# A change to a kernel

A Trainium2 kernel in raw Bass. Each change is traced through the code before it is run; then its result is given, and at the end why.

## The inputs

From the reference program:

~~~python
D_MODEL = 1024
BATCH = 1
SEQ = 512
DEPTH = 2
CTX_LEN = 256
GRID_W = 64
Q_BLOCK = 128
ROPE_THETA = 10000.0
EPS = 1e-6
F_GROUPS = 4
F_GROUP_DIM = 128
F_WIDTH = F_GROUPS * F_GROUP_DIM
MLA_HEADS = 8
MLA_Q_RANK = 256
MLA_KV_RANK = 256
MLA_NOPE_DIM = 64
MLA_ROPE_DIM = 32
MLA_QK_DIM = MLA_NOPE_DIM + MLA_ROPE_DIM
MLA_V_DIM = 64
MLA_WIDTH = MLA_HEADS * MLA_V_DIM
GQA_HEADS = 8
GQA_KV_HEADS = 2
GQA_GROUP = GQA_HEADS // GQA_KV_HEADS
GQA_HEAD_DIM = 64
GQA_WIDTH = GQA_HEADS * GQA_HEAD_DIM
GQA_KV_WIDTH = GQA_KV_HEADS * GQA_HEAD_DIM
N_BRANCHES = 3
D_FF = 4 * D_MODEL
N_MOD = 6
KV_COLS = MLA_KV_RANK + MLA_ROPE_DIM + 2 * GQA_KV_WIDTH
KV_SPLITS = (MLA_KV_RANK, MLA_KV_RANK + MLA_ROPE_DIM, MLA_KV_RANK + MLA_ROPE_DIM + GQA_KV_WIDTH)
REST_SPLITS = (F_WIDTH, F_WIDTH + MLA_Q_RANK, F_WIDTH + MLA_Q_RANK + GQA_WIDTH)
IN_COLS = KV_COLS + F_WIDTH + MLA_Q_RANK + GQA_WIDTH + N_BRANCHES * D_MODEL
HEAD_DIM = 64
N_A_LAYERS = DEPTH // 2
MEM_HEADS = 4
def setup_inputs(seed=0):
    out = dict(first_inputs(seed))
    for name, value in second_inputs(seed + 1).items():
        if name != "x":
            out[name + "_2"] = value
    return out
def setup_inputs(seed=0):
    import zlib
    import numpy as np
    out = dict(_drawn_inputs(seed))
    spreads = {}
    factors = {'ctx': 7.273,
     'b_ada': 4.072,
     'b_gate': 8.0,
     'mla_q_g': 8.0,
     'mla_kv_g': 8.0,
     'w_uq': 6.29,
     'w_uk': 6.879,
     'gqa_q_g': 8.0,
     'gqa_k_g': 8.0,
     'a_norm_2': 3.991,
     'a_q_norm_2': 8.0,
     'a_k_norm_2': 7.757,
     'a_lambda_q1_2': 3.689,
     'a_subln_2': 7.095,
     'kv_norm_2': 8.0,
     'b_norm_2': 8.0,
     'mem_norm_2': 8.0,
     'mem_q_norm_2': 8.0,
     'mem_k_norm_2': 8.0}
    for name, (base, spread) in spreads.items():
        noise = np.random.default_rng([zlib.crc32(name.encode()), seed]).standard_normal(out[name].shape)
        drawn = base * np.exp(spread * noise) if base else spread * noise
        out[name] = __import__('jax').numpy.asarray(drawn.astype(out[name].dtype))
    for name, factor in factors.items():
        out[name] = (out[name] * factor).astype(out[name].dtype)
    return out
~~~

## The kernel

This version passes the check below. Parts that the changes do not touch are left out, as marked.

~~~python
from collections import namedtuple
from contextlib import ExitStack, contextmanager
import itertools
from math import sqrt
import numpy as np
import concourse.bass as bass
from concourse import mybir
F32 = mybir.dt.float32
F32R = mybir.dt.float32r
I32 = mybir.dt.int32
ALU = mybir.AluOpType
ACT = mybir.ActivationFunctionType
AX_X = mybir.AxisListType.X
ds = bass.ds
P = 128
D = 1024
KD = D // P
S, M = 512, 256
T = S + M
# ... lines 20 to 52 left out
        self.sem, self.n = sem, 0
class Chain:
    def __init__(self, sem):
        self.sem, self.base, self.k = sem, 0, 0
    def link(self, eng, ins):
        self.k += 1
        ins.then_inc(self.sem, 1)
        eng.wait_ge(self.sem, self.base + self.k)
# ... lines 61 to 78 left out
def build(nc, A, out):
    ctx = ExitStack()
    with ctx:
# ... lines 82 to 89 left out
        def signal(name):
            return Signal(ctx.enter_context(nc.semaphore(name)))
# ... lines 92 to 97 left out
        HT = placed("HT", KD, T)
        ring = [placed(f"ring{s}", SLOT) for s in range(SLOTS)]
        U = placed("U", 34128)
# ... lines 101 to 119 left out
        MIX = view(0, KD, T)
# ... lines 121 to 128 left out
        GB_ROWS = view(at_ft, 2, D)
# ... lines 130 to 138 left out
        HT_LO = rounded_view("ht_lo", "HT", 0, KD, T)
# ... lines 140 to 153 left out
        turn_taken = signal("turn_taken")
        hi_ready = signal("hi_ready")
# ... lines 156 to 158 left out
        hi_back = signal("hi_back")
        scales_ready = signal("scales_ready")
        wo_loaded = signal("wo_loaded")
# ... lines 162 to 167 stand in the diff
        bias_loaded = signal("bias_loaded")
        sil_ready = signal("sil_ready")
        bias_turned = signal("bias_turned")
# ... lines 171 to 204 left out
        dve_chain = Chain(ctx.enter_context(nc.semaphore("dve_chain")))
# ... lines 206 to 219 left out
        def split_operand(src, hi, lo, n):
            with block() as b:
                @b.scalar
                def _(act):
                    for k in range(KD):
                        act.activation(hi[:, k, 0:n], src[:, k, 0:n], ACT.Copy).then_inc(act_done.sem, 1)
# ... lines 226 to 244 left out
        def gemm(G, mms, evac, depth, split=None, join=True, ready=None, loads=None, macs=None, behind=None, between=None):
            n, parts, issue = streams[at_stream[0]]
            at_stream[0] += 1
            with block(join) as b:
# ... lines 249 to 266 left out
                def _(pe):
                    def body(i):
                        for s in range(SLOTS):
                            pe.wait_ge(ring_full[s].sem, i * (16 * parts) + ring_full[s].n + 16 * parts)
                            for g in range(G):
# ... lines 272 to 278 left out
                                for m, (bank, cols, pairs) in enumerate(mms(s, g, (s * G + g) % depth)):
                                    for k, (lhsT, rhs) in enumerate(pairs):
# ... lines 281 to 285 left out
                                        if piece is not None:
# ... lines 287 to 292 left out
                if split:
# ... lines 294 to 296 left out
                    def splitter(eng):
                        def body(i):
                            for s in range(SLOTS):
                                if name[s] is None:
# ... lines 301 to 303 left out
                                for q in range(pieces):
                                    piece = slice(q * cols[s] // pieces, (q + 1) * cols[s] // pieces)
                                    w, h = ring[s][:, piece], hi[s][:, piece]
                                    if scale[s] is not None:
# ... lines 308 to 374 left out
        def ada_first():
            with block(False) as b:
# ... lines 377 to 385 left out
                def _(dve):
                    dve.wait_ge(bias_turned.sem, 1)
                    turned = ps[:, 7, 0:DEPTH * 6 * KD].rearrange("p (l j) -> p l j", l=DEPTH)
                    for c in range(2):
                        for part in range(6):
                            js = slice(part * KD, (part + 1) * KD)
                            last = dve.tensor_scalar(modc[:, :, js, c], turned[:, :, js], float(part % 3 == 1), None, ALU.add)
# ... lines 393 to 402 left out
            with block(False) as b:
# ... lines 404 to 410 left out
                def _(dve):
                    dve.wait_ge(mod_turned.sem, 1)
                    m = modc[:, 0, 0:2 * KD, :]
                    dve.tensor_tensor(m, m, ps[:, 7, 0:4 * KD].rearrange("p (a b) -> p a b", b=2),
                                      ALU.add).then_inc(mod_ready.sem, 1)
# ... lines 416 to 418 left out
        class Macs:
            done = 0
            def __init__(self, units, conds, bank, first=0):
                self.units, self.conds, self.bank, self.first = units, conds, bank, first
# ... lines 423 to 427 left out
            def unit(self, slot_index):
                u = slot_index - self.first
# ... lines 430 to 436 left out
            def sp(self, sp, slot_index):
# ... lines 438 to 441 left out
                if u is not None:
                    for q in (2, 3):
                        self.load(sp, u, q)
                if self.unit(slot_index - 1) is not None:
                    self.store(sp, self.unit(slot_index - 1))
                if u is not None:
# ... lines 448 to 464 left out
            def pieces(self, dve, slot_index, q0, q1):
                u = self.unit(slot_index)
                if u is None:
                    return
                for q in range(q0, q1):
# ... lines 470 to 474 left out
                    for i in range(2):
                        for c in range(self.conds):
# ... lines 477 to 479 left out
                            else:
                                ins = dve.scalar_tensor_tensor(acc, w, by, acc, ALU.mult, ALU.add)
# ... lines 482 to 485 left out
            def pe(self, pe, slot_index):
                u = self.unit(slot_index)
                if u is None:
# ... lines 489 to 500 left out
            def take(self, dve, slot_index):
                u = self.unit(slot_index)
                if u is None:
# ... lines 504 to 506 left out
                if part % 3 == 2:
                    dve.wait_ge(mac_bias.sem, 32 * (self.row_base + self.rows[u + 1]))
                    dve.tensor_tensor(MAC_ROW[0:2, :], ps[0:2, self.bank, :], MAC_ROW[0:2, :], ALU.add).then_inc(mac_taken.sem, 1)
                else:
# ... lines 511 to 513 left out
                    dve.tensor_tensor(m, m, sums, ALU.add).then_inc(mac_taken.sem, 1)
# ... lines 515 to 528 left out
        RSTD = stat[:, 44:50]
# ... lines 530 to 538 left out
        def inverse_root(dve, v, n):
# ... lines 540 to 543 left out
            dve_chain.link(dve, dve.tensor_scalar(half, half, -0.5, 1.5, ALU.mult, ALU.add))
            dve_chain.link(dve, dve.tensor_tensor(v, r, half, ALU.mult))
        Pass = namedtuple("Pass", "xn turned taken hi ht var root")
        def tile_pass(nt, roots):
            p = Pass(xn_ready.n, turn_done.n, turn_taken.n, hi_ready.n, ht_ready.n, var_ready.n, root_ready.n)
            for sg in (xn_ready, turn_done, turn_taken, hi_ready, ht_ready):
# ... lines 550 to 553 left out
        def spread(dve, p, t, eps, j, square=False):
            r, half, v = ROOT[:, t:t + 1], stat[:, 336 + t:337 + t], RSTD[:, t:t + 1]
            stats(dve, [t])
            spread_of = MV[:, t, 1:2]
            if square:
                mean = MV[:, t, 0:1]
                dve_chain.link(dve, dve.tensor_scalar(v, mean, mean, spread_of, ALU.mult, ALU.add))
                spread_of = v
            dve.tensor_scalar(v, spread_of, eps, None, ALU.add).then_inc(var_ready.sem, 1)
# ... lines 563 to 565 left out
            dve_chain.link(dve, dve.tensor_scalar(half, half, -0.5, 1.5, ALU.mult, ALU.add))
            dve_chain.link(dve, dve.tensor_scalar(v, half, r, None, ALU.mult))
        def root(act, p, t, j):
            act.wait_ge(var_ready.sem, p.var + j + 1)
            act.activation(ROOT[:, t:t + 1], RSTD[:, t:t + 1], ACT.Sqrt).then_inc(root_ready.sem, 1)
# ... lines 571 to 577 stand in the diff
                pe.wait_ge(turn_taken.sem, p.taken + n - 1)
            for k in range(KD):
                last = pe.transpose(ps[:, bank + k // 4, k % 4 * P:(k % 4 + 1) * P], xn[:, k * P:(k + 1) * P], ident[:, :])
            last.then_inc(turn_done.sem, 1)
        def place_tile(act, p, l, part, t, bank):
            who = 0 if t < XT else 1
            tokens = slice(t * P, (t + 1) * P)
            act.wait_ge(turn_done.sem, p.turned + t + 1)
            for k in range(KD):
                last = act.activation(HT[:, k, tokens], ps[:, bank + k // 4, k % 4 * P:(k % 4 + 1) * P], ACT.Identity,
# ... lines 588 to 594 stand in the diff
            act.wait_ge(turn_done.sem, p.turned + n + 1)
            for k in range(KD):
# ... lines 597 to 604 stand in the diff
            pool.tensor_tensor(HT_LO[:, :, tokens], HT[:, :, tokens], HT_HI[:, :, tokens].bitcast(F32),
                               ALU.subtract).then_inc(ht_ready.sem, 1)
        def store_hi(sp, p):
            sp.wait_ge(hi_ready.sem, p.hi + NT)
            sp.dma_start(hi_d, HT_HI[:, :, :].bitcast(F32)).then_inc(hi_stored.sem, 16)
        XNS = view(0, NT, D)
        def first_ht():
            p = tile_pass(NT, NT)
            with block(False) as b:
                @b.vector
                def _(dve):
                    for t in range(NT):
# ... lines 617 to 621 left out
                        dve.tensor_scalar(XNS[:, t, :], X[:, t, :], MV[:, t, 0:1], RSTD[:, t:t + 1],
# ... lines 623 to 628 left out
            with block(False) as b:
# ... lines 630 to 636 left out
                        turn_tile(pe, p, t, XNS[:, t, :], 2 * (t % 2))
                @b.scalar
                def _(act):
# ... lines 640 to 645 stand in the diff
                        rest_tile(pool, p, t)
            loaded.n += 96
            hi_stored.n += 16
            return p
        HT_HI = rounded_view("ht_hi", "U", at_ot, KD, T)
        PROJECT_W = [rounded_view(f"project_w_hi{s}", "U", at_xn + D + s * KD * 320, KD * 320) for s in range(SLOTS)]
        def project(nt, width, col, dst, join=True, ready=None, macs=None):
            def mms(s, g, d):
                tokens = slice(g * P, (g + 1) * P)
                return [(4 + d, width, [p for k in range(KD) for p in parts(HT_HI[:, k, tokens], HT_LO[:, k, tokens],
                                                                           *weight_parts(s, PROJECT_W, width, k, 0, width))])]
            def evac(b, n):
                @b.scalar
                def _(act):
                    def body(i):
                        for s in range(2):
                            for g in range(nt):
                                d = s * nt + g
                                act.wait_ge(mm_done.sem, i * (2 * nt) + mm_done.n + d + 1)
                                act.activation(dst[:, g, ds(i * (2 * width) + col + s * width, width)],
                                               ps[:, 4 + d % 4, 0:width], ACT.Copy).then_inc(evac_done.sem, 1)
# ... lines 667 to 681 left out
        def fourier(nt):
# ... lines 683 to 688 left out
            with block() as b:
# ... lines 690 to 721 left out
                def _(act):
                    def sums(i):
                        t0, n, toks, step, f = groups[i]
                        half = toks // 2
                        for trig in range(2):
                            src, to = ps[:, 2 * (i % 2) + trig], AB[i % 2][:, trig]
                            act.wait_ge(mm_done.sem, mm_done.n + sums_at(i, trig))
                            act.activation(to[:, 0:half + 1], src[:, 0:half + 1], ACT.Copy, scale=sqrt(step))
                            act.activation(to[:, half + 1:toks], src[:, half - 1:0:-1], ACT.Copy,
                                           scale=(1 - 2 * trig) * sqrt(step)).then_inc(evac_done.sem, 1)
                    def transform(i):
                        t0, n, toks, step, f = groups[i]
                        act.wait_ge(mm_done.sem, mm_done.n + transform_at(i))
                        act.activation(FT[:, f, t0 * P:t0 * P + toks], ps[:, 4 + i % 2, 0:toks],
                                       ACT.Copy).then_inc(evac_done.sem, 1)
# ... lines 737 to 750 left out
        def squares(dve, src, sums, width):
# ... lines 752 to 756 left out
            dve_chain.link(dve, dve.tensor_reduce(sums, v, AX_X, ALU.add))
            dve_chain.link(dve, dve.tensor_scalar(sums, sums, 1.0 / width, EPS, ALU.mult, ALU.add))
        def turn(dve, src, first, second, cos, sin, tmps, done=None):
            a, c, d, e = tmps
            dve.tensor_tensor(a, first, cos, ALU.mult)
            dve.tensor_tensor(c, second, sin, ALU.mult)
            dve.tensor_tensor(d, first, sin, ALU.mult)
            dve_chain.link(dve, dve.tensor_tensor(e, second, cos, ALU.mult))
            dve.tensor_tensor(first, a, c, ALU.subtract)
            last = dve.tensor_tensor(second, d, e, ALU.add)
# ... lines 767 to 819 left out
        def transposes(jobs, stores=()):
            with block() as b:
# ... lines 822 to 831 left out
                def _(act):
                    for n, (srcs, evs) in enumerate(jobs):
# ... lines 834 to 836 left out
                        for dst, (r0, r1), (c0, c1), gain in evs:
                            src = ps[r0:r1, 2 * (n % 4):2 * (n % 4) + 2, :].rearrange("p a b -> p (a b)")[:, c0:c1]
                            last = (act.activation(dst, src, ACT.Copy) if gain is None
                                    else act.activation(dst, src, ACT.Copy, scale=gain) if isinstance(gain, float)
# ... lines 841 to 865 left out
        def up(nt, nq):
# ... lines 867 to 877 left out
            with block(False) as b:
# ... lines 879 to 888 left out
                def _(act):
                    for g, (pairs, cols, dst, gain) in enumerate(groups):
# ... lines 891 to 894 left out
                        (act.activation(dst, src, ACT.Copy) if gain is None else
                         act.activation(dst, src, ACT.Copy, scale=gain)).then_inc(evac_done.sem, 1)
# ... lines 897 to 902 left out
                def _(dve):
                    for i in range(HB - 1):
                        ones_row(dve, i)
                    for p in range(2):
                        ones = slice(HD, P) if p == 0 else slice(0, HD)
# ... lines 908 to 953 left out
        def attend(l, nq):
# ... lines 955 to 1009 left out
            with block(False) as b:
# ... lines 1011 to 1020 left out
                def _(pe):
# ... lines 1022 to 1050 left out
                    def scores(g):
# ... lines 1052 to 1058 left out
                        for i in range(2 if j == 6 else 1):
                            t = XT + i if j == 6 else j
                            q = slice(S, T) if j == 6 else slice(0, S)
                            k = slice(t * P, (t + 1) * P)
# ... lines 1063 to 1070 left out
                    def values(g):
# ... lines 1072 to 1079 left out
                        for i in range(2 if j == 6 else 1):
                            t = XT + i if j == 6 else j
                            c = slice(i * M, (i + 1) * M) if j == 6 else slice(0, S)
# ... lines 1083 to 1099 left out
                    for n, (kind, h, i) in enumerate(prologue):
                        piece(h, i) if kind == "piece" else maximum(h, i) if kind == "maximum" else maxima_turned(h)
                        if value_tile(n) is not None:
# ... lines 1103 to 1112 left out
                def _(act):
                    def piece(h, i):
# ... lines 1115 to 1117 left out
                        for what, tiles, at in piece_parts(h, i):
# ... lines 1119 to 1121 left out
                            last = act.activation(dst[0:w, c0:c1], src, ACT.Copy)
                            if not mla(h):
                                again = KL[kbuf(h)][0:HD] if what == "k" else QH[h % HB][HD:P]
                                last = act.activation(again[:, c0:c1], src, ACT.Copy)
                        last.then_inc(j_rounded.sem, 1)
                    def exponentials(g):
# ... lines 1128 to 1135 left out
                        act.activation(PH[g % PB][:, :], PF[g % PB], ACT.Copy).then_inc(p_rounded.sem, 1)
                    def inverse_sums(h, part):
                        r = h % 2 * HD
                        ones = slice(HD - r, P - r)
# ... lines 1140 to 1146 left out
                    for n, (kind, h, i) in enumerate(prologue):
                        if kind == "piece":
                            piece(h, i)
                        if (t := value_tile(n)) is not None:
                            past(act, mm_done, v_mm, t + 1)
                            act.activation(VF[:, t, :], ps[:, 5 + t % 3, :], ACT.Copy).then_inc(evac_done.sem, 1)
# ... lines 1153 to 1159 left out
                def _(dve):
# ... lines 1161 to 1195 left out
                    def output(h, part):
                        r = h % 2 * HD
                        v, ones = slice(r, r + HD), slice(HD - r, P - r)
# ... lines 1199 to 1227 left out
                def _(pool):
# ... lines 1229 to 1237 left out
                    def head_values(h, part):
# ... lines 1239 to 1242 left out
                        cols = slice(0, HD) if p == 0 else slice(HD, P)
# ... lines 1244 to 1303 left out
        def gated(l, nq, macs):
            halves = [(0, 512), (512, T)] if nq == NT else [(0, 512)]
            G = 3 * len(halves)
# ... lines 1307 to 1315 left out
            def evac(b, n):
# ... lines 1317 to 1327 left out
                def _(dve):
                    for i in range(n // 2):
                        for s in range(2):
                            for g in range(G):
# ... lines 1332 to 1335 left out
                                mix = MIX[:, ds(i * 2 + s, 1), c0:c1].rearrange("p a b -> p (a b)")
# ... lines 1337 to 1339 left out
                                else:
                                    dve_chain.link(dve, dve.tensor_tensor(sig, sig, y, ALU.mult))
                                    dve.wait_ge(evac_done.sem, i * (2 * G) + evac_done.n + s * G + g)
                                    dve.tensor_tensor(acc if br == 1 else mix, acc, sig, ALU.add).then_inc(evac_done.sem, 1)
# ... lines 1344 to 1353 left out
            def loads(sp, free):
# ... lines 1355 to 1361 left out
                for i, name in enumerate(("ln1_g", "ln1_b")):
                    sp.dma_start(GB_ROWS[:, i, :], A[name][l].partition_broadcast(P)).then_inc(gb_loaded.sem, 16)
# ... lines 1364 to 1385 left out
        def mix_norm(l, nq, G, macs):
            order = ([(0, 0), (0, 1), (1, 0), (1, 1)] if l else [(0, 0), (1, 0), (0, 1), (1, 1)]) + [(t, h) for t in range(2, nq) for h in range(2)]
            place = {th: i for i, th in enumerate(order)}
            second = place[0, 1]
# ... lines 1390 to 1395 stand in the diff
                def _(pe):
                    for i, (t, h) in enumerate(order):
                        if i == 0:
# ... lines 1399 to 1417 left out
                def _(dve):
                    def residual(t, h):
# ... lines 1420 to 1426 left out
                        dve.scalar_tensor_tensor(x, x, ALPHA, SUMS[:, h, :], ALU.mult, ALU.add).then_inc(wo_taken.sem, 1)
                        return i
                    def norms(t, i):
# ... lines 1430 to 1435 left out
                        dve.tensor_scalar(SHIFT[:, t:t + 1], MV[:, t, 0:1], RSTD[:, t:t + 1], -1.0, ALU.mult,
# ... lines 1437 to 1454 left out
                def _(act):
                    act.wait_ge(mixed.sem, mixed_now)
                    act.wait_ge(ring_full[1].sem, ring_full[1].n + 16)
                    for q in range(W_PIECES // 2):
                        two = slice(q * 2 * WN // W_PIECES, (q + 1) * 2 * WN // W_PIECES)
                        act.activation(W_HI[1][:, two], ring[1][:, two], ACT.Copy).then_inc(w_rounded[1].sem, 1)
                    for t in range(nq):
                        if t == 2:
                            macs.all_taken(act)
# ... lines 1464 to 1469 stand in the diff
                            act.wait_ge(turn_done.sem, p.turned + (4 if t == 5 else t))
                        act.activation(mix_xn(l, t), X[:, t, :], ACT.Identity, scale=RSTD[:, t:t + 1],
                                       bias=SHIFT[:, t:t + 1]).then_inc(xn_ready.sem, 1)
                @b.gpsimd
                def _(pool):
                    pool.wait_ge(gb_loaded.sem, gb_loaded.n + 32)
                    for i in range(2):
                        pool.tensor_scalar(GB_ROWS[:, i, :], GB_ROWS[:, i, :], ALPHA, None, ALU.mult).then_inc(gb_scaled.sem, 1)
                    for q in range(W_PIECES):
                        piece = slice(q * WN // W_PIECES, (q + 1) * WN // W_PIECES)
                        pool.wait_ge(w_rounded[1].sem, w_rounded[1].n + q // 2 + 1)
                        last = pool.tensor_tensor(W_LO[1][:, piece], ring[1][:, piece], W_HI[1][:, piece].bitcast(F32),
                                                  ALU.subtract)
# ... lines 1483 to 1491 stand in the diff
                sg.n += 2 * nq
            w_rounded[1].n += W_PIECES // 2
            w_split[1].n += 1
# ... lines 1495 to 1498 left out
        CH = 4
# ... lines 1500 to 1512 left out
        def w2_chunk(sp, l, s, c, halves=1):
            n = CH // halves
            for i in range(halves):
                first = (c * CH + i * n) * P
                sp.dma_start(slot(s, n, D, i * n * D), A["w2"][l][first:first + n * P, :].rearrange(
                    "(k p) n -> p k n", k=n)).then_inc((late_full if i else ring_full[s]).sem, 16)
        def mlp(l, nq, mix, wo_done_at):
# ... lines 1520 to 1522 left out
            G, Z = CH * nh, 2 * nq
# ... lines 1524 to 1533 left out
            LAST = CHUNKS - 1
            more = l + 1 < DEPTH
            late = mix_late(l)
            mem = [] if more else range(XT, NT)
# ... lines 1538 to 1543 stand in the diff
                shape = "p (k n) -> p k n"
                width = D if w2 else CH * P
                hi = W_HI[s][:, :].rearrange(shape, n=width)[:, tile, n0:n1]
                lo = W_LO[s].rearrange(shape, n=width)[:, tile, n0:n1]
                return hi, lo
            with block(False) as b:
                @b.sync
                def _(sp):
                    sp.wait_ge(z_ready.sem, wo_done_at)
                    w1_chunk(sp, l, W1, 1)
                    sp.wait_ge(ht_ready.sem, mix.ht + nq)
# ... lines 1555 to 1558 left out
                    for i, name in enumerate(("ln2_g", "ln2_b")):
                        sp.dma_start(GB_ROWS[:, i, :], A[name][l].partition_broadcast(P)).then_inc(gb_loaded.sem, 16)
# ... lines 1561 to 1578 left out
                def _(pe):
                    def hidden(c):
                        w = W1 if c else W2
                        pe.wait_ge(split[w].sem, split[w].n + c)
                        for g in range(groups(c)):
                            f, (c0, c1) = g % CH, halves_of(c)[g // CH]
                            if c == 0 and g in late:
                                turn_tile(pe, mix, late[g], mix_xn(l, late[g]), mix_turn_bank(l, late[g]))
                            if c == 0 and g % CH == 0:
                                pe.wait_ge(ht_ready.sem, mix.ht + c1 // P)
                            if c == 0 and g in (0, 2):
                                pe.wait_ge(turn_taken.sem, mix.taken + nq - 3 + g // 2)
                            if at(c, g) >= 3:
                                pe.wait_ge(h_taken.sem, h_taken.n + at(c, g) - 3)
                            for k in range(KD):
                                hi, lo = weights(w, k, f * P, (f + 1) * P, False)
                                x = HT_HI[:, k, c0:c1], HT_LO[:, k, c0:c1]
# ... lines 1596 to 1634 left out
                    for z in range(Z):
                        if z >= 4:
                            output(z, (LAST - 1) * Z, [(LAST - 1, W2), (LAST, W1)])
                        if z % 2 == 0 and z >= 4:
                            turn_tile(pe, p, first + z // 2 - 2, xn, 2 * (z // 2 % 2))
                    for t in range(nq - 2, nq):
                        turn_tile(pe, p, first + t, xn, 2 * (t % 2))
                placed_at = {2: 2, 3: 3} if l else late
                @b.scalar
                def _(act):
# ... lines 1645 to 1649 left out
                    def round_(s, n, w=slice(0, WN)):
# ... lines 1651 to 1654 left out
                        act.activation(W_HI[s][:, w], ring[s][:, w], ACT.Copy).then_inc(rounded[s].sem, 1)
                    for c in range(CHUNKS):
# ... lines 1657 to 1659 left out
                            for n, t in enumerate(mem):
                                root(act, p, t, n)
                        for g in range(groups(c)):
# ... lines 1663 to 1668 stand in the diff
                                else:
                                    round_(W1, 0)
                            relu(c, g)
# ... lines 1672 to 1675 left out
                    def placed(t):
                        if more:
                            place_tile(act, p, l + 1, 0, t, 2 * (t % 2))
                        else:
# ... lines 1680 to 1689 stand in the diff
                            act.wait_ge(turn_done.sem, p.turned + first + t)
                        if more:
                            act.activation(xn, X[:, t, :], ACT.Identity, scale=RSTD[:, t:t + 1],
                                           bias=SHIFT[:, t:t + 1]).then_inc(xn_ready.sem, 1)
                        else:
# ... lines 1695 to 1700 stand in the diff
                        f, (c0, c1) = g % CH, halves_of(c)[g // CH]
                        r = RELU[:, g % 2, 0:c1 - c0]
                        hi, lo = A_HI[c % 2][:, f, c0:c1], A_LO[c % 2][:, f, c0:c1]
# ... lines 1704 to 1707 left out
                    def rest(s, n, w=slice(0, WN)):
# ... lines 1709 to 1711 left out
                    def output(base, z):
# ... lines 1713 to 1718 left out
                        dve.tensor_tensor(x, x, PROD[h], ALU.add).then_inc(z_taken.sem, 1)
                    for c in range(CHUNKS):
                        if c == 4 and not more:
                            second_angles(dve)
                        if c == 5:
                            for n, t in enumerate(mem):
                                spread(dve, p, t, EPS, n, True)
                                dve.tensor_scalar(X[:, t, :], X[:, t, :], RSTD[:, t:t + 1], None,
# ... lines 1727 to 1745 left out
                    for t in range(nq):
# ... lines 1747 to 1749 left out
                        spread(dve, p, t, EPS, first + 2 * t)
                        gain_bias(dve, t)
                        spread(dve, p, t, EPS, first + 2 * t + 1, not more)
                        dve.tensor_scalar(SHIFT[:, t:t + 1], MV[:, t, 0:1], RSTD[:, t:t + 1], -1.0, ALU.mult,
                                          ALU.mult).then_inc(scales_ready.sem, 1)
                @b.gpsimd
                def _(pool):
                    for t in late.values():
                        rest_tile(pool, mix, t)
# ... lines 1759 to 1765 stand in the diff
                sg.n += LAST * Z
            for s, n, halves in ((W1, CHUNKS, 2), (W2, LAST, 1)):
                rounded[s].n += n + halves - 1
# ... lines 1769 to 1827 left out
        def second_angles(dve):
# ... lines 1829 to 1833 left out
            for i in range(2):
                L(dve, dve.tensor_tensor(LROW[:, 2 * i, :], LROW[:, 2 * i, :], LROW[:, 2 * i + 1, :], ALU.mult))
                L(dve, dve.tensor_reduce(lam[:, i:i + 1], LROW[:, 2 * i, :], AX_X, ALU.add))
            L(dve, dve.tensor_copy(POSF, POSI))
            L(dve, dve.tensor_tensor(ANG, bc(POSF, 2, 8), bc(INV, 1, XT), ALU.mult))
            L(dve, dve.tensor_scalar(TURNS, ANG, 1.0 / (2 * np.pi), 12582912.0, ALU.mult, ALU.add))
            L(dve, dve.tensor_scalar(TURNS, TURNS, -12582912.0, None, ALU.add))
            for part in TWO_PI:
                L(dve, dve.scalar_tensor_tensor(ANG, TURNS, -part, ANG, ALU.mult, ALU.add))
# ... lines 1843 to 1845 left out
            dve.tensor_scalar(TURNS, TURNS, float(np.pi / 2), None, ALU.add).then_inc(angles_ready.sem, 1)
            dve.wait_ge(turns_ready.sem, 4)
            L(dve, dve.tensor_tensor(lam[:, 2:3], lam[:, 1:2], lam[:, 0:1], ALU.subtract))
            L(dve, dve.tensor_scalar(lam[:, 2:3], lam[:, 2:3], -LAMBDA_0, None, ALU.add))
# ... lines 1850 to 1855 left out
        B_FIRST = rounded_view("b_first", "U", 23552, 4, S)
        B_NEXT = rounded_view("b_next", "U", 31744, 2, S)
# ... lines 1858 to 1866 left out
        def part_of(x, k, tokens):
            return x[k][:, tokens] if isinstance(x, list) else x[:, k, tokens]
        def project2(tiles, width, src, dst, w_hi=None, join=True, ready=None, bank=0, behind=None, beside=None,
                     gain=None, by=("vector", "vector"), between=None):
            n0 = len(tiles)
            def mms(s, g, d):
                t = tiles[g]
                tokens = slice(t * P, (t + 1) * P)
                if w_hi:
                    pairs = [p for k in range(KD) for p in parts(part_of(src[0], k, tokens), part_of(src[1], k, tokens),
                                                                *weight_parts(s, w_hi, width, k, 0, width))]
                else:
                    pairs = [(src[:, k, tokens], slot(s, KD, width)[:, k, :]) for k in range(KD)]
                return [(bank + d, width, pairs)]
            def evac(b, n):
                @b.scalar
                def _(act):
                    def body(i):
                        for s in range(2):
                            for g in range(n0):
# ... lines 1887 to 1890 left out
                                act.activation(dst[:, g, ds(i * (2 * width) + s * width, width)],
                                               ps[:, bank + d % 4, 0:width], ACT.Copy).then_inc(evac_done.sem, 1)
# ... lines 1893 to 1895 left out
        def features(tiles, src, dst, func, w_hi, by="vector", beside=None, hi=None, lo=None, scale=1.0, join=True, gain=None,
                     ready=None, behind=None):
            def mms(s, g, d):
                return [(d, S, [p for k in range(KD) for p in parts(
                    *weight_parts(s, w_hi, tiles * P, k, g * P, (g + 1) * P), part_of(src[0], k, slice(0, S)), part_of(src[1], k, slice(0, S)))])]
# ... lines 1901 to 1927 left out
        class HeadNorms:
# ... lines 1929 to 1938 left out
            def squares(self, dve, which):
                for i in which:
                    src, v = self.groups[i][0], self.sums[i]
                    for t in range(0, src.shape[1], 2):
                        two, sq = src[:, t:t + 2], self.spare(0, src[:, t:t + 2].shape[1:])
                        dve_chain.link(dve, dve.tensor_tensor(sq, two, two, ALU.mult))
                        dve_chain.link(dve, dve.tensor_reduce(v[:, t:t + 2], sq, AX_X, ALU.add))
            def means(self, dve):
                v = RS[:, 0:self.count]
                dve.tensor_scalar(v, v, 1.0 / HD, EPS, ALU.mult, ALU.add).then_inc(var_ready.sem, 1)
# ... lines 1949 to 1956 left out
            def gained(self, dve):
# ... lines 1958 to 1977 left out
        class Out:
# ... lines 1979 to 1991 left out
            def round(self, act, i):
                act.wait_ge(ring_full[i].sem, self.full[i] + 16)
                for k in self.order:
                    act.activation(OUT_W[self.l][i][k][:, :], slot(i, KD, 512)[:, k, :], ACT.Copy).then_inc(w_rounded[i].sem, 1)
# ... lines 1996 to 2000 left out
            def products(self, pe, i, t, k):
                tokens = slice(t * P, (t + 1) * P)
                for n, (lhsT, rhs) in enumerate(parts(Y2H[self.l][:, k, tokens], Y2L[self.l][:, k, tokens],
# ... lines 2004 to 2008 left out
            def first(self, pe, which):
# ... lines 2010 to 2015 left out
            def finish(self, which, banks_read, entry=None):
                with block(entry is None) as b:
# ... lines 2018 to 2024 left out
                    def _(pe):
                        self.first(pe, which)
# ... lines 2027 to 2034 left out
                    def _(dve):
                        self.rest(dve, 1)
                        for i in range(2):
                            for t in range(XT):
                                dve.wait_ge(mm_done.sem, mm_done.n + i * XT + t + 1)
                                x = X[:, t, i * 512:(i + 1) * 512]
                                last = dve.tensor_tensor(x, x, ps[:, i * XT + t, :], ALU.add)
# ... lines 2042 to 2049 left out
        class Entry:
# ... lines 2051 to 2061 left out
            def norm(self, dve, t):
# ... lines 2063 to 2067 left out
                dve.tensor_scalar(self.source(t), X[:, t, :], RSTD[:, t:t + 1], None, ALU.mult).then_inc(xn_ready.sem, 1)
            def place(self, act, t):
                act.wait_ge(turn_done.sem, self.p.turned + t + 1)
                tokens = slice(t * P, (t + 1) * P)
                four = [ps[:, self.bank(t) + i, :].rearrange("p (k n) -> p k n", n=P) for i in range(2)]
                if t < XT:
                    first = B_FIRST[:, :, tokens], B_NEXT[:, :, tokens]
                    act.activation(first[0], four[0], ACT.Copy)
                    act.activation(first[1], four[1][:, 0:2, :], ACT.Copy)
                    act.activation(B_LAST[:, :, tokens], four[1][:, 2:4, :], ACT.Copy)
                    for i in range(2):
                        last = act.activation(HT[:, 4 * i:4 * i + 4, tokens], four[i], ACT.Copy)
                else:
                    for k in range(KD):
                        act.activation(HT[:, k, tokens], four[k // 4][:, k % 4, :], ACT.Identity, scale=gains[:, 4, k:k + 1])
                        last = act.activation(MEM_HI[:, k, (t - XT) * P:(t - XT + 1) * P], four[k // 4][:, k % 4, :],
                                              ACT.Identity, scale=gains[:, 4, k:k + 1])
                last.then_inc(turn_taken.sem, 1)
            def rest(self, pool, t):
                pool.wait_ge(turn_taken.sem, self.p.taken + t + 1)
                tokens = slice(t * P, (t + 1) * P)
                x, lo = HT[:, :, tokens], HT_LO[:, :, tokens]
                if t < XT:
                    pool.tensor_tensor(lo[:, 0:4], x[:, 0:4], B_FIRST[:, :, tokens].bitcast(F32), ALU.subtract)
                    pool.tensor_tensor(lo[:, 4:6], x[:, 4:6], B_NEXT[:, :, tokens].bitcast(F32), ALU.subtract)
                    last = pool.tensor_tensor(lo[:, 6:8], x[:, 6:8], B_LAST[:, :, tokens].bitcast(F32), ALU.subtract)
# ... lines 2094 to 2101 left out
            def weights_rounded(self, act, q):
                act.wait_ge(w_scaled.sem, q + 1)
                c = slice(q * 768, (q + 1) * 768)
                act.activation(B_W[0][:, c], ring[0][:, c], ACT.Copy).then_inc(w_rounded[0].sem, 1)
            def weights_rest(self, pool, q):
                pool.wait_ge(w_rounded[0].sem, self.rounded + q + 1)
                c = slice(q * 768, (q + 1) * 768)
# ... lines 2109 to 2115 left out
        Q2H, Q2L, K2H, K2L = [
            [[rounded_view(f"{n}{i}_{l}", "HT", (4 * i + j) * S, S) for i in range(LINES - 1)] +
             [rounded_view(f"{n}3_{l}", "U", first + 640 + j * S, S)] for l, first in enumerate((21504, 21888))]
            for j, n in enumerate(("q2_hi", "q2_lo", "k2_hi", "k2_lo"))]
        VMH, VML = [[[rounded_view(f"{n}{p}_{l}", "U", first + 2688 + p * 512 + j * 256, CT, P) for p in range(2)]
                     for l, first in enumerate((21504, 21888))] for j, n in enumerate(("vm_hi", "vm_lo"))]
# ... lines 2122 to 2141 left out
        def softmaxes(l, qm, out):
# ... lines 2143 to 2164 left out
            v_at = {c: max(base[c] - 6, base[ends(same_v[c]) + 1] if same_v[c] is not None else -6) for c in firsts}
# ... lines 2166 to 2205 left out
            def v_parts(c):
                w = jobs[c]
                if w.mem:
                    at = slice(0, HD) if w.head % 2 == 0 else slice(HD, P)
# ... lines 2210 to 2213 left out
            def mem_rows(c):
                r = jobs[c].head % 2 * HD
                return slice(r, r + HD), slice(HD - r, P - r)
            def chunk(c, of=OT2[l]):
                return of[:, 6 + jobs[c].head // 2 if jobs[c].mem else jobs[c].head, :]
            with block(False) as b:
# ... lines 2220 to 2320 left out
                def _(act):
                    def piece(c, i):
# ... lines 2323 to 2327 left out
                        act.activation(again, src, ACT.Copy).then_inc(j_rounded.sem, 1)
# ... lines 2329 to 2335 left out
                    def values_rounded(c):
# ... lines 2337 to 2339 left out
                        act.activation(hi, src, ACT.Copy).then_inc(v_rounded.sem, 1)
# ... lines 2341 to 2377 left out
                def _(dve):
# ... lines 2379 to 2404 left out
                    def output(c):
# ... lines 2406 to 2413 left out
                        else:
# ... lines 2415 to 2417 left out
                            dve.tensor_tensor(on, on, r, ALU.add).then_inc(o_taken.sem, 1)
# ... lines 2419 to 2537 left out
        def sticks(out):
# ... lines 2539 to 2541 left out
            UP = len(kinds)
# ... lines 2543 to 2550 left out
            with block(False) as b:
                @b.tensor
                def _(pe):
# ... lines 2554 to 2573 left out
                    def exponents(u):
# ... lines 2575 to 2579 left out
                        first = u // UP * UP
# ... lines 2581 to 2722 left out
        def second_block():
# ... lines 2724 to 2731 left out
            taken = evac_done.n
            def behind(dve, slot_index):
                if slot_index == 5:
                    dve.wait_ge(evac_done.sem, taken + 5 * XT)
# ... lines 2736 to 2755 left out
            def mem_placed(pe, g):
                if g in (0, 2):
                    pe.wait_ge(turn_taken.sem, entry.p.taken + XT + 1 + g // 2)
# ... lines 2759 to 2828 left out
        def memory_and_queries(split_b, entry):
            def mms(s, g, d):
# ... lines 2831 to 2835 left out
                tokens = slice(g * P, (g + 1) * P)
# ... lines 2837 to 2839 left out
            def evac(b, n):
                @b.scalar
                def _(act):
                    for s in range(2):
                        for g in range(4):
                            act.wait_ge(mm_done.sem, mm_done.n + s * 4 + g + 1)
                            dst = QM2[:, g, :] if s else MK[1][:, g % 2, g // 2 * 256:g // 2 * 256 + 256]
                            act.activation(dst, ps[:, g, 0:256], ACT.Copy).then_inc(evac_done.sem, 1)
# ... lines 2848 to 2856 left out
        def normed_heads(tiles, src, dst, w_hi, memory):
# ... lines 2858 to 2871 left out
            with block(False) as b:
                @b.scalar
                def _(act):
                    act.wait_ge(ring_full[0].sem, ring_full[0].n + 16)
                    for q in range(4):
                        piece = slice(q * tiles * 2 * P, (q + 1) * tiles * 2 * P)
                        act.activation(w_hi[0][:, piece], ring[0][:, piece], ACT.Copy).then_inc(w_rounded[0].sem, 1)
# ... lines 2879 to 2901 left out
        for l in range(DEPTH):
# ... lines 2903 to 2915 left out
            G = gated(l, nq, macs)
            mix, wo_done_at = mix_norm(l, nq, G, macs)
# ... lines 2918 to 2963 left out
~~~

## The check

Each version is built for the chip and then run in the instruction-level simulator with its race detector on. The run must end, and the outputs must be finite and agree with the reference within bounds. A version can fail by a data race, a semaphore race, a deadlock, NaN or inf, wrong values, a read of memory that it has not written, or a refusal by the build. The simulator fills memory that was never written with NaN and refuses most reads of bytes that still belong to an earlier tile.

## Change 1, to the kernel above

~~~diff
--- before.py
+++ after.py
@@ -162,6 +162,7 @@
         g_loaded = signal("g_loaded")
         gb_loaded = signal("gb_loaded")
         gb_scaled = signal("gb_scaled")
+        tile_gained = signal("tile_gained")
         x_loaded = signal("x_loaded")
         ctx_loaded = signal("ctx_loaded")
         c_loaded = signal("c_loaded")
@@ -571,7 +572,8 @@
         def gain_bias(dve, t):
             x = X[:, t, :]
             dve_chain.link(dve, dve.scalar_tensor_tensor(x, x, MV[:, t, 0:1], GB_ROWS[:, 0, :], ALU.subtract, ALU.mult))
-            dve_chain.link(dve, dve.scalar_tensor_tensor(x, x, RSTD[:, t:t + 1], GB_ROWS[:, 1, :], ALU.mult, ALU.add))
+            dve.scalar_tensor_tensor(x, x, RSTD[:, t:t + 1], GB_ROWS[:, 1, :], ALU.mult, ALU.add).then_inc(tile_gained.sem, 1)
+            dve.wait_ge(tile_gained.sem, tile_gained.n + t + 1)
         def turn_tile(pe, p, n, xn, bank):
             pe.wait_ge(xn_ready.sem, p.xn + n + 1)
             if n >= 2:
@@ -588,7 +590,9 @@
                                       scale=modc[:, l, (part + 1) * KD + k, who:who + 1],
                                       bias=modc[:, l, part * KD + k, who:who + 1])
             last.then_inc(turn_taken.sem, 1)
-            act.wait_ge(turn_taken.sem, p.taken + t + 1)
+        def round_tile(act, p, t, n=None):
+            tokens = slice(t * P, (t + 1) * P)
+            act.wait_ge(turn_taken.sem, p.taken + (t if n is None else n) + 1)
             act.activation(HT_HI[:, :, tokens], HT[:, :, tokens], ACT.Copy).then_inc(hi_ready.sem, 1)
         def gain_tile(act, p, n, t, bank):
             tokens = slice(t * P, (t + 1) * P)
@@ -597,8 +601,6 @@
                 last = act.activation(HT[:, k, tokens], ps[:, bank + k // 4, k % 4 * P:(k % 4 + 1) * P], ACT.Identity,
                                       scale=gains[:, int(t >= XT), k:k + 1])
             last.then_inc(turn_taken.sem, 1)
-            act.wait_ge(turn_taken.sem, p.taken + n + 1)
-            act.activation(HT_HI[:, :, tokens], HT[:, :, tokens], ACT.Copy).then_inc(hi_ready.sem, 1)
         def rest_tile(pool, p, t, n=None):
             tokens = slice(t * P, (t + 1) * P)
             pool.wait_ge(hi_ready.sem, p.hi + (t if n is None else n) + 1)
@@ -640,6 +642,7 @@
                     act.wait_ge(mod_ready.sem, 1)
                     for t in range(NT):
                         place_tile(act, p, 0, 0, t, 2 * (t % 2))
+                        round_tile(act, p, t)
                 @b.gpsimd
                 def _(pool):
                     for t in range(NT):
@@ -1390,6 +1393,7 @@
             late = mix_late(l).values()
             mixed, mixed_now = evac_done, evac_done.n
             p = tile_pass(nq, 2 * nq)
+            gained = tile_gained.n
             wo_done, wo_taken = z_ready, z_taken
             with block(False) as b:
                 @b.tensor
@@ -1464,6 +1468,8 @@
                         if t >= 2:
                             place_tile(act, p, l, 3, t - 2, mix_turn_bank(l, t - 2))
                         root(act, p, t, 2 * t)
+                        if t >= 2:
+                            round_tile(act, p, t - 2)
                         root(act, p, t, 2 * t + 1)
                         act.wait_ge(scales_ready.sem, scales_ready.n + t + 1)
                         if t in ((1,) if l else (1, 2, 5)):
@@ -1483,9 +1489,12 @@
                     last.then_inc(w_split[1].sem, 1)
                     for t in range(nq):
                         if t not in late:
+                            if t + 3 < nq:
+                                pool.wait_ge(tile_gained.sem, gained + t + 3)
                             rest_tile(pool, p, t)
             wo_done_at = wo_done.n + 2 * nq
             scales_ready.n += nq
+            tile_gained.n += nq
             for sg in (ring_full[0], ring_full[1], wo_loaded):
                 sg.n += 16
             for sg in (wo_done, wo_taken):
@@ -1538,6 +1547,7 @@
             first = len(mem)
             p = tile_pass(nq + first, 2 * nq + first)
             xn = XN if more else view(32448, D)
+            gained = tile_gained.n
             def half_of(i):
                 return slice(i * WN // 2, (i + 1) * WN // 2)
             def weights(s, tile, n0, n1, w2):
@@ -1663,6 +1673,7 @@
                             if c == 0 and g in placed_at:
                                 t = placed_at[g]
                                 place_tile(act, mix, l, 3, t, mix_turn_bank(l, t))
+                                round_tile(act, mix, t)
                             if g == (next_w2 if c else max(late) + 1):
                                 if c:
                                     round_(W2, c - 1)
@@ -1680,10 +1691,13 @@
                             gain_tile(act, p, first + t, t, 2 * (t % 2))
                     for n, t in enumerate(mem):
                         gain_tile(act, p, n, t, 2 * n)
+                        round_tile(act, p, t, n)
                     for t in range(nq):
                         if t >= 2:
                             placed(t - 2)
                         root(act, p, t, first + 2 * t)
+                        if t >= 2:
+                            round_tile(act, p, t - 2, first + t - 2)
                         root(act, p, t, first + 2 * t + 1)
                         act.wait_ge(scales_ready.sem, scales_ready.n + t + 1)
                         if t:
@@ -1695,6 +1709,7 @@
                             act.activation(xn, X[:, t, :], ACT.Copy, scale=RSTD[:, t:t + 1]).then_inc(xn_ready.sem, 1)
                     for t in range(nq - 2, nq):
                         placed(t)
+                        round_tile(act, p, t, first + t)
                 @b.vector
                 def _(dve):
                     def hidden(c, g):
@@ -1759,7 +1774,10 @@
                     for n, t in enumerate(mem):
                         rest_tile(pool, p, t, n)
                     for t in range(nq):
+                        if t + 2 < nq:
+                            pool.wait_ge(tile_gained.sem, gained + t + 3)
                         rest_tile(pool, p, t, first + t)
+            tile_gained.n += nq
             for sg in (h_ready, h_taken, a_ready):
                 sg.n += at(CHUNKS)
             for sg in (z_ready, z_taken):
~~~

### Trace

1. The diff, in order:
- New semaphore `tile_gained`.
- `gain_bias`: the second DVE op on `X[:, t, :]` now increments `tile_gained` and DVE waits for `tile_gained.n + t + 1`, in place of a `dve_chain` link.
- `place_tile` and `gain_tile` lose the `turn_taken` wait and the `HT_HI` copy. `round_tile(act, p, t, n=None)` holds both.
- `first_ht`: `round_tile` right after `place_tile`.
- `mix_norm`: `gained` is saved, `round_tile(t - 2)` comes after the first root, Pool waits on `tile_gained`, and `tile_gained.n += nq`.
- `mlp`: `gained` is saved, a round follows the late places, the mem gains and the tail, and one stands after the first root in the loop. Pool waits, and `tile_gained.n += nq`.

2. The `gain_bias` pair. The first op links through `dve_chain`, so DVE waits before the second op reads `x`. The second increments `tile_gained` and DVE then waits. With `.n` = 0, tile 0 waits for 1, tile 3 for 4, tile 5 for 6. One engine makes every increment, one per tile, and DVE waits after each, so value t + 1 means tiles 0..t have landed. The next `spread` reads `X` only after that wait, so the read-after-write that the Trainium skill's VectorE page says DRAIN does not cover is still held by a semaphore. `dve_chain` loses one link; `link` counts `k` only when called, so increments and waits shrink together.

3. Do the bases line up over phases? Layer 0 has nq = 6 in `mix_norm`: base 0, and 6 after. `mlp` layer 0 adds 6, to 12. Layer 1 with nq = 4: 12 to 16, then 20. Each `+=` stands outside the `with block`, as `scales_ready.n += nq` does, and `gained` is read before the block. The `mlp` loop prints exactly one `gain_bias(dve, t)` per t. The body of `norms` in `mix_norm` is partly left out; `tile_pass(nq, 2 * nq)` and roots 2t and 2t+1 per tile match one gain between two spreads, and `order` brings the tiles up in ascending order. That unseen call is not guessed further.

4. Does each place get its round?
- `first_ht`: t = 0..5, six rounds.
- `mix_norm` nq = 6: at t = 2 place 0 and round 0; at t = 5 place 3 and round 3. Tiles 4 and 5 are the late ones.
- `mlp` late places: `placed_at` is iterated with a place and a round each. For l = 1 mix does 0 and 1, and `placed_at` gives 2 and 3.
- `mlp` tail: the loop does 0..nq-3, the last loop nq-2 and nq-1, both with a round.
- Mem: tiles 4 and 5 with n = 0, 1.

So `hi_ready` receives the same number of increments in the same tile order.

5. Round thresholds. The mem tile at n = 1 waits for `p.taken + 2`, which its own `gain_tile` reached. The tail tile t = 0 with first = 2 waits for `p.taken + 3`, correct after two mem tiles. With `more`, first = 0, so the threshold is t + 1, as before. Only `root` lies between place and round; it touches `ROOT`, `RSTD`, `var_ready` and `root_ready`, never `turn_taken`. `tokens` is redefined inside `round_tile`, and `place_tile` and `gain_tile` keep their own.

6. Could something use HT or HT_HI between place and round? `HT_LO` is a view of "HT" at offset 0, so Pool overwrites HT in place. `rest_tile` first waits for `hi_ready` at `p.hi + n + 1`, which comes from the finished copy. The next place writes other token columns and is issued after the round. PE reads of `HT_HI` are behind `ht_ready`, which Pool gives later still. DVE, released by root 2t, may now run beside round(t-2); its gain and stats touch `X`, `stat`, `GB_ROWS`, and no printed DVE write goes to HT or HT_HI. Those accesses remain disjoint.

7. Could the delayed round make a cycle? ACT at t = 2: place 0 (gives `turn_taken`), root(4) waits for DVE `var_ready`, round 0. DVE needs PE's output product for tile 2. PE's `turn_tile` for tile n waits for `turn_taken` at `p.taken + n - 1`, i.e. tile n-2 placed, and that increment still precedes the root. In the `mlp` tail, `turn_tile` at z = 4 turns tile 0 and waits only for `xn_ready`; at z = 8 it turns tile 2 and needs tile 0 placed, which ACT does at t = 2. No printed PE wait in the tail is on the new pass's `hi_ready` or `ht_ready`.

8. Pool waits in `mix_norm`. nq = 6: t = 0 waits for gained + 3, t = 1 for + 4, t = 2 for + 5, t = 3 none. nq = 4: t = 0 waits for + 3, t = 1 none. All are at most nq. The gain of tile t + 2 needs root 2(t + 2), which ACT issues just before round t. Does DVE need Pool meanwhile? It needs `gb_scaled` and the W1 low parts reach PE through `w_split`; both are issued by Pool before this loop. The chain runs onward without returning to `rest_tile`.

9. Pool waits in `mlp`. nq = 6: t = 0 waits for + 3, t = 3 for + 6, t = 4 and 5 none. nq = 4: t = 0 for + 3, t = 1 for + 4. Pool's late rests and mem rests come first without the new wait, so `ht_ready` for `mix`, on which PE's `hidden(0)` and the GB_ROWS reload depend, is not behind it. Hidden c = 0 at columns 256..512 needs four tiles, all rounded in mix for l = 0; for l = 1 the late rounds at g = 2 and 3 precede later work, as before. The `gb_loaded` and `gb_scaled` Pool lines are in `mix_norm`; their position before its rests is kept by the diff.

10. Semaphore races. `tile_gained` has one incrementing engine, with a DVE wait after every increment, and it is never cleared in the printed lines. Pool's waits are on single ordered values. The allocation adds one semaphore; the total cannot be formed from the printed lines. Operands are unchanged in kind, and Pool still touches SBUF only.

11. Weighing: every moved copy keeps its source wait, its count and its reader gate. The riskiest new access is the delayed `HT_HI` copy running beside the DVE gain and ahead of Pool's in-place overwrite; `pool.wait_ge(hi_ready.sem, ...)` closes it. The remaining doubt lies in the unseen `norms` lines and unseen callers. The forecast is a pass.

Verdict before the run: it passes the check (chance of passing: 88 in 100).

### Result

The version passed the check. It also gave the right result on a Trainium2 chip.

## Why change 1 passed

A near version deadlocked:

~~~text
DeadlockException: Deadlock detected!
simulate(): machine quiescent with 19 timeline(s) still parked — deadlock:
  core 0 I-11789: parked on SemWait { wait: SyncWait { sync_type: semaphore, id: 102, ant_name: Some("mm_done"), wait_mode: sem_ge_imm, wait_value: Some(181), wait_reg: None }, receive_overhead_ns: 4 }
  core 0 I-12157: parked on SemWait { wait: SyncWait { sync_type: semaphore, id: 103, ant_name: Some("evac_done"), wait_mode: sem_ge_imm, wait_value: Some(181), wait_reg: None }, receive_overhead_ns: 7 }
[cut]
~~~

From that version to this one:

~~~diff
--- before.py
+++ after.py
@@ -1674,4 +1674,5 @@
                                 t = placed_at[g]
                                 place_tile(act, mix, l, 3, t, mix_turn_bank(l, t))
+                                round_tile(act, mix, t)
                             if g == (next_w2 if c else max(late) + 1):
                                 if c:
~~~

The easiest place to break is the group of tiles that `mix_norm` leaves for `mlp`. `place_tile` used to end with the copy into `HT_HI` and its `hi_ready` increment, so every call site now needs its own `round_tile`. With nq = 6, `mix_norm` places and rounds tiles 0 to 3; tiles 4 and 5 are placed in `mlp` through `placed_at`. There `round_tile(act, mix, t)` keeps the count whole.

The near version lacks exactly that line. Pool's `rest_tile(pool, mix, t)` waits at `pool.wait_ge(hi_ready.sem, p.hi + (t if n is None else n) + 1)`, which is p.hi + 5 for tile 4, while only p.hi + 4 arrived. It then never signals `ht_ready`, for which PE waits in `pe.wait_ge(ht_ready.sem, mix.ht + c1 // P)` and SP in `sp.wait_ge(ht_ready.sem, mix.ht + nq)`.

The message shows waits on `mm_done` and `evac_done` at 181 and is cut; these are likely later waits behind the same stall, since it does not name `hi_ready`. The rule comes from the code: each threshold needs its own increment, and no other line supplies it.

The trace in hindsight. The forecast was right. Step 4 decided it, by pairing each place with a round, the late tiles included; the near version's deadlock confirms that pairing matters.

Step 7 is false for layer 1: "at z = 4 turns tile 0 and waits only for xn_ready". There `first` = 2, so n = 2 and PE also waits for `turn_taken` at p.taken + 1, met by the first memory tile. Its "at z = 8" does not occur there, since Z = 8; tile 2 is turned in the last loop.

Step 9's "needs four tiles" rests on the left-out `halves_of`. Step 3 rests on the unseen `norms` body. The pass settles the doubts about those gains and the semaphore total.

To carry over. When a helper is split into two and the second half carries a semaphore increment, list every call site of the first half, those in a later phase included, and check that each tile still gets the second half before the wait that counts it.
